# PSUM bank assignment and engine interleaving of the first normalisation with the first two adaptive-modulation chunks

A Trainium2 kernel in raw Bass, reviewed for correctness before it was run.

## The reference

~~~python
import jax, jax.numpy as jnp
from jax import lax
import numpy as np
D_MODEL = 2048
BATCH = 1
SEQ = 128
DEPTH = 1
DEC_BATCH = 1
DEC_SEQ = 128
PAST_LEN = 128
GRID_W = 64
NORM_EPS = 1e-6
M_HEADS = 4
M_QK = 128
M_V = 256
M_CHUNK = 64
M_QK_W = M_HEADS * M_QK
M_V_W = M_HEADS * M_V
M_GATES = 4 * M_HEADS
A_HEADS = 16
A_KV = 4
A_GROUP = A_HEADS // A_KV
A_HD = 64
A_Q_W = A_HEADS * A_HD
A_KV_W = A_KV * A_HD
WINDOW = 128
ROPE_THETA = 10000.0
D_FF = 5632
N_MOD = 9
IN_SIZES = (M_QK_W, M_QK_W, M_V_W, M_V_W, M_GATES, A_Q_W, A_KV_W, A_KV_W, D_MODEL, D_MODEL)
IN_COLS = 2 * M_QK_W + 2 * M_V_W + M_GATES + A_Q_W + 2 * A_KV_W + 2 * D_MODEL
kernel_name = 'hybrid_mlstm_swa_flow_step'
def rms_norm(x, w):
    xf = x.astype(jnp.float32)
    y = xf * lax.rsqrt(jnp.mean(xf * xf, axis=-1, keepdims=True) + NORM_EPS)
    return (y * w.astype(jnp.float32)).astype(x.dtype)
def modulation(cond, ada_w, ada_b):
    mod = jax.nn.silu(cond) @ ada_w + ada_b
    return jnp.split(mod[..., None, :], N_MOD, axis=-1)
def modulate(h, shift, scale):
    return h * (1 + scale) + shift
def swiglu(h, wi, wo):
    g, u = jnp.split(h @ wi, 2, axis=-1)
    return (jax.nn.silu(g) * u) @ wo
def ffn_sublayer(x, shift, scale, gate, norm_w, wi, wo):
    return x + 0.5 * gate * swiglu(modulate(rms_norm(x, norm_w), shift, scale), wi, wo)
def mixer_inputs(x, shift, scale, norm_w, w_in):
    z = modulate(rms_norm(x, norm_w), shift, scale) @ w_in
    idx, acc = [], 0
    for s in IN_SIZES[:-1]:
        acc += s
        idx.append(acc)
    return jnp.split(z, idx, axis=-1)
def rope_1d(x, pos):
    nf = x.shape[-1] // 2
    inv = ROPE_THETA ** (-jnp.arange(nf, dtype=jnp.float32) / nf)
    ang = pos.astype(jnp.float32)[:, None] * inv
    cos = jnp.cos(ang)[:, None, :]
    sin = jnp.sin(ang)[:, None, :]
    xf = x.astype(jnp.float32)
    x1, x2 = xf[..., :nf], xf[..., nf:]
    return jnp.concatenate([x1 * cos - x2 * sin, x1 * sin + x2 * cos], axis=-1).astype(x.dtype)
def axial_rope(x):
    n_tok = x.shape[1]
    rows = n_tok // GRID_W
    row = jnp.repeat(jnp.arange(rows), GRID_W)
    col = jnp.tile(jnp.arange(GRID_W), rows)
    half = A_HD // 2
    return jnp.concatenate([rope_1d(x[..., :half], row), rope_1d(x[..., half:], col)], axis=-1)
def mlstm_scan(q, k, v, ig, lf, C0, n0, m0):
    bsz, nh, n_tok, _ = q.shape
    nc = n_tok // M_CHUNK
    def chunks(a):
        return jnp.moveaxis(a.reshape(a.shape[:2] + (nc, M_CHUNK) + a.shape[3:]), 2, 0)
    tril = jnp.tril(jnp.ones((M_CHUNK, M_CHUNK), dtype=bool))
    def step(carry, inp):
        C, n, m = carry
        qc, kc, vc, ic, fc = inp
        b = jnp.cumsum(fc, axis=-1)
        dmat = jnp.where(tril, b[..., :, None] - b[..., None, :] + ic[..., None, :], -jnp.inf)
        inter = b + m[..., None]
        m_t = jnp.maximum(inter, jnp.max(dmat, axis=-1))
        s = jnp.einsum('bhtd,bhsd->bhts', qc, kc) * jnp.exp(dmat - m_t[..., None])
        decay = jnp.exp(inter - m_t)
        num = jnp.einsum('bhts,bhsv->bhtv', s, vc) + decay[..., None] * jnp.einsum('bhvd,bhtd->bhtv', C, qc)
        den = jnp.sum(s, axis=-1) + decay * jnp.einsum('bhd,bhtd->bht', n, qc)
        h = num / jnp.maximum(jnp.abs(den), jnp.exp(-m_t))[..., None]
        b_last = b[..., -1]
        g = b_last[..., None] - b + ic
        m_new = jnp.maximum(b_last + m, jnp.max(g, axis=-1))
        wk = jnp.exp(g - m_new[..., None])
        carry_decay = jnp.exp(b_last + m - m_new)
        C_new = carry_decay[..., None, None] * C + jnp.einsum('bhsv,bhsd->bhvd', vc * wk[..., None], kc)
        n_new = carry_decay[..., None] * n + jnp.einsum('bhs,bhsd->bhd', wk, kc)
        return (C_new, n_new, m_new), h
    (C, n, m), h = lax.scan(step, (C0, n0, m0), (chunks(q), chunks(k), chunks(v), chunks(ig), chunks(lf)))
    h = jnp.moveaxis(h, 0, 2).reshape(bsz, nh, n_tok, M_V)
    return h, C, n, m
def mlstm_branch(mq, mk, mv, mo, mg, gate_b, norm_w, C0, n0, m0):
    bsz, n_tok, _ = mq.shape
    f32 = jnp.float32
    def heads(a, d):
        return a.reshape(bsz, n_tok, M_HEADS, d).transpose(0, 2, 1, 3).astype(f32)
    q = heads(mq, M_QK) * (M_QK ** -0.5)
    k = heads(mk, M_QK)
    v = heads(mv, M_V)
    g = (mg.astype(f32) + gate_b.astype(f32)).transpose(0, 2, 1)
    i_f, f_f, i_b, f_b = jnp.split(g, 4, axis=1)
    C0, n0, m0 = C0.astype(f32), n0.astype(f32), m0.astype(f32)
    h_f, C_f, n_f, m_f = mlstm_scan(q, k, v, i_f, jax.nn.log_sigmoid(f_f), C0[:, 0], n0[:, 0], m0[:, 0])
    def rev(a):
        return jnp.flip(a, axis=2)
    h_b, C_b, n_b, m_b = mlstm_scan(rev(q), rev(k), rev(v), rev(i_b), rev(jax.nn.log_sigmoid(f_b)),
                                    C0[:, 1], n0[:, 1], m0[:, 1])
    h = h_f + rev(h_b)
    h = h * lax.rsqrt(jnp.mean(h * h, axis=-1, keepdims=True) + NORM_EPS)
    h = h.transpose(0, 2, 1, 3).reshape(bsz, n_tok, M_V_W) * norm_w.astype(f32)
    h = h * jax.nn.sigmoid(mo.astype(f32))
    states = (jnp.stack([C_f, C_b], axis=1), jnp.stack([n_f, n_b], axis=1), jnp.stack([m_f, m_b], axis=1))
    return h.astype(mq.dtype), states
def attn_qkv(aq, ak, av, q_norm_w, k_norm_w):
    bsz, n_tok, _ = aq.shape
    q = rms_norm(aq.reshape(bsz, n_tok, A_HEADS, A_HD), q_norm_w)
    k = rms_norm(ak.reshape(bsz, n_tok, A_KV, A_HD), k_norm_w)
    v = av.reshape(bsz, n_tok, A_KV, A_HD)
    return q, k, v
def context_attention(q, k, v, sink):
    bsz, n_tok = q.shape[:2]
    qg = q.reshape(bsz, n_tok, A_KV, A_GROUP, A_HD)
    s = jnp.einsum('btkgd,bskd->bkgts', qg, k, preferred_element_type=jnp.float32) * (A_HD ** -0.5)
    sk = jnp.broadcast_to(sink.astype(jnp.float32).reshape(1, A_KV, A_GROUP, 1, 1), s.shape[:-1] + (1,))
    p = jax.nn.softmax(jnp.concatenate([s, sk], axis=-1), axis=-1)[..., :-1]
    o = jnp.einsum('bkgts,bskd->btkgd', p.astype(v.dtype), v)
    return o.reshape(bsz, n_tok, A_Q_W)
def latent_attention(q, k, v, ck, cv, sink):
    bsz, n_tok = q.shape[:2]
    W = WINDOW
    nb = n_tok // W
    n_ctx = ck.shape[1]
    qb = q.reshape(bsz, nb, W, A_KV, A_GROUP, A_HD)
    pad = ((0, 0), (W, W), (0, 0), (0, 0))
    kb = jnp.pad(k, pad).reshape(bsz, nb + 2, W, A_KV, A_HD)
    vb = jnp.pad(v, pad).reshape(bsz, nb + 2, W, A_KV, A_HD)
    kw = jnp.concatenate([kb[:, :-2], kb[:, 1:-1], kb[:, 2:]], axis=2)
    vw = jnp.concatenate([vb[:, :-2], vb[:, 1:-1], vb[:, 2:]], axis=2)
    scale = A_HD ** -0.5
    s_loc = jnp.einsum('bnikgd,bnjkd->bkgnij', qb, kw, preferred_element_type=jnp.float32) * scale
    blk = jnp.arange(nb)[:, None, None]
    qpos = blk * W + jnp.arange(W)[None, :, None]
    kpos = (blk - 1) * W + jnp.arange(3 * W)[None, None, :]
    valid = (jnp.abs(kpos - qpos) <= WINDOW) & (kpos >= 0) & (kpos < n_tok)
    s_loc = jnp.where(valid, s_loc, -jnp.inf)
    s_ctx = jnp.einsum('bnikgd,bskd->bkgnis', qb, ck, preferred_element_type=jnp.float32) * scale
    sk = jnp.broadcast_to(sink.astype(jnp.float32).reshape(1, A_KV, A_GROUP, 1, 1, 1), s_loc.shape[:-1] + (1,))
    p = jax.nn.softmax(jnp.concatenate([s_loc, s_ctx, sk], axis=-1), axis=-1)
    p_loc = p[..., :3 * W].astype(v.dtype)
    p_ctx = p[..., 3 * W:3 * W + n_ctx].astype(v.dtype)
    o = jnp.einsum('bkgnij,bnjkd->bnikgd', p_loc, vw) + jnp.einsum('bkgnis,bskd->bnikgd', p_ctx, cv)
    return o.reshape(bsz, n_tok, A_Q_W)
def merge_branches(hm, ha, gm, ga, w_proj_m, w_proj_a, w_out):
    return (jax.nn.sigmoid(gm) * (hm @ w_proj_m) + jax.nn.sigmoid(ga) * (ha @ w_proj_a)) @ w_out
def setup_inputs(seed: int = 0) -> dict:
    key = jax.random.key(seed)
    ks = jax.random.split(key, 40)
    f32 = jnp.float32
    def nrm(k, shape, scale):
        return jax.random.normal(k, shape, f32) * scale
    gate_b = jnp.concatenate([
        nrm(ks[30], (DEPTH, M_HEADS), 0.1),
        3.0 + nrm(ks[31], (DEPTH, M_HEADS), 0.5),
        nrm(ks[32], (DEPTH, M_HEADS), 0.1),
        3.0 + nrm(ks[33], (DEPTH, M_HEADS), 0.5)], axis=-1)
    return {
        'x_prompt': nrm(ks[0], (BATCH, SEQ, D_MODEL), 1.0),
        'x_sample': nrm(ks[1], (DEC_BATCH, DEC_SEQ, D_MODEL), 1.0),
        'cache_attn_k': nrm(ks[2], (DEC_BATCH, DEPTH, PAST_LEN, A_KV, A_HD), 1.0),
        'cache_attn_v': nrm(ks[3], (DEC_BATCH, DEPTH, PAST_LEN, A_KV, A_HD), 1.0),
        'state_mlstm_C': nrm(ks[4], (DEC_BATCH, DEPTH, 2, M_HEADS, M_V, M_QK), 1.0),
        'state_mlstm_n': nrm(ks[5], (DEC_BATCH, DEPTH, 2, M_HEADS, M_QK), 1.0),
        'state_mlstm_m': nrm(ks[6], (DEC_BATCH, DEPTH, 2, M_HEADS), 1.0),
        'c': nrm(ks[7], (DEC_BATCH, D_MODEL), 1.0),
        'c_ctx': nrm(ks[8], (D_MODEL,), 1.0),
        'ada_w': nrm(ks[9], (DEPTH, D_MODEL, N_MOD * D_MODEL), D_MODEL ** -0.5),
        'ada_b': nrm(ks[10], (DEPTH, N_MOD * D_MODEL), 0.01),
        'norm_ffn1_w': 1.0 + nrm(ks[11], (DEPTH, D_MODEL), 0.05),
        'ffn1_wi': nrm(ks[12], (DEPTH, D_MODEL, 2 * D_FF), D_MODEL ** -0.5),
        'ffn1_wo': nrm(ks[13], (DEPTH, D_FF, D_MODEL), D_FF ** -0.5),
        'norm_mix_w': 1.0 + nrm(ks[14], (DEPTH, D_MODEL), 0.05),
        'w_in': nrm(ks[15], (DEPTH, D_MODEL, IN_COLS), D_MODEL ** -0.5),
        'mlstm_gate_b': gate_b,
        'mlstm_norm_w': 1.0 + nrm(ks[16], (DEPTH, M_V_W), 0.05),
        'attn_q_norm_w': 1.0 + nrm(ks[17], (DEPTH, A_HD), 0.05),
        'attn_k_norm_w': 1.0 + nrm(ks[18], (DEPTH, A_HD), 0.05),
        'attn_sink': nrm(ks[19], (DEPTH, A_HEADS), 0.5),
        'w_proj_m': nrm(ks[20], (DEPTH, M_V_W, D_MODEL), M_V_W ** -0.5),
        'w_proj_a': nrm(ks[21], (DEPTH, A_Q_W, D_MODEL), A_Q_W ** -0.5),
        'w_out': nrm(ks[22], (DEPTH, D_MODEL, D_MODEL), D_MODEL ** -0.5),
        'norm_ffn2_w': 1.0 + nrm(ks[23], (DEPTH, D_MODEL), 0.05),
        'ffn2_wi': nrm(ks[24], (DEPTH, D_MODEL, 2 * D_FF), D_MODEL ** -0.5),
        'ffn2_wo': nrm(ks[25], (DEPTH, D_FF, D_MODEL), D_FF ** -0.5),
    }
def reference(x_prompt, x_sample, cache_attn_k, cache_attn_v, state_mlstm_C, state_mlstm_n, state_mlstm_m,
              c, c_ctx, ada_w, ada_b, norm_ffn1_w, ffn1_wi, ffn1_wo, norm_mix_w, w_in, mlstm_gate_b,
              mlstm_norm_w, attn_q_norm_w, attn_k_norm_w, attn_sink, w_proj_m, w_proj_a, w_out,
              norm_ffn2_w, ffn2_wi, ffn2_wo):
    f32 = jnp.float32
    xc = x_prompt
    bp = x_prompt.shape[0]
    zero_C = jnp.zeros((bp, 2, M_HEADS, M_V, M_QK), f32)
    zero_n = jnp.zeros((bp, 2, M_HEADS, M_QK), f32)
    zero_m = jnp.zeros((bp, 2, M_HEADS), f32)
    ks_out, vs_out, Cs_out, ns_out, ms_out = [], [], [], [], []
    for l in range(DEPTH):
        sh1, sc1, g1, sh2, sc2, g2, sh3, sc3, g3 = modulation(c_ctx, ada_w[l], ada_b[l])
        xc = ffn_sublayer(xc, sh1, sc1, g1, norm_ffn1_w[l], ffn1_wi[l], ffn1_wo[l])
        mq, mk, mv, mo, mg, aq, ak, av, gm, ga = mixer_inputs(xc, sh2, sc2, norm_mix_w[l], w_in[l])
        hm, (C_l, n_l, m_l) = mlstm_branch(mq, mk, mv, mo, mg, mlstm_gate_b[l], mlstm_norm_w[l],
                                           zero_C, zero_n, zero_m)
        q, k, v = attn_qkv(aq, ak, av, attn_q_norm_w[l], attn_k_norm_w[l])
        ha = context_attention(q, k, v, attn_sink[l])
        xc = xc + g2 * merge_branches(hm, ha, gm, ga, w_proj_m[l], w_proj_a[l], w_out[l])
        xc = ffn_sublayer(xc, sh3, sc3, g3, norm_ffn2_w[l], ffn2_wi[l], ffn2_wo[l])
        ks_out.append(k)
        vs_out.append(v)
        Cs_out.append(C_l)
        ns_out.append(n_l)
        ms_out.append(m_l)
    y_prompt = xc
    new_attn_k = jnp.stack(ks_out, axis=1)
    new_attn_v = jnp.stack(vs_out, axis=1)
    new_mlstm_C = jnp.stack(Cs_out, axis=1)
    new_mlstm_n = jnp.stack(ns_out, axis=1)
    new_mlstm_m = jnp.stack(ms_out, axis=1)
    xs = x_sample
    for l in range(DEPTH):
        sh1, sc1, g1, sh2, sc2, g2, sh3, sc3, g3 = modulation(c, ada_w[l], ada_b[l])
        xs = ffn_sublayer(xs, sh1, sc1, g1, norm_ffn1_w[l], ffn1_wi[l], ffn1_wo[l])
        mq, mk, mv, mo, mg, aq, ak, av, gm, ga = mixer_inputs(xs, sh2, sc2, norm_mix_w[l], w_in[l])
        hm, _ = mlstm_branch(mq, mk, mv, mo, mg, mlstm_gate_b[l], mlstm_norm_w[l],
                             state_mlstm_C[:, l], state_mlstm_n[:, l], state_mlstm_m[:, l])
        q, k, v = attn_qkv(aq, ak, av, attn_q_norm_w[l], attn_k_norm_w[l])
        q = axial_rope(q)
        k = axial_rope(k)
        ha = latent_attention(q, k, v, cache_attn_k[:, l], cache_attn_v[:, l], attn_sink[l])
        xs = xs + g2 * merge_branches(hm, ha, gm, ga, w_proj_m[l], w_proj_a[l], w_out[l])
        xs = ffn_sublayer(xs, sh3, sc3, g3, norm_ffn2_w[l], ffn2_wi[l], ffn2_wo[l])
    y_sample = xs
    return (y_prompt, y_sample, new_attn_k, new_attn_v, new_mlstm_C, new_mlstm_n, new_mlstm_m)
_drawn_inputs = setup_inputs
def setup_inputs(seed=0):
    import zlib
    import numpy as np
    out = dict(_drawn_inputs(seed))
    spreads = {}
    factors = {'cache_attn_k': 2.826,
     'state_mlstm_n': 6.27,
     'state_mlstm_m': 2.808,
     'norm_ffn1_w': 2.733,
     'mlstm_norm_w': 6.427,
     'attn_q_norm_w': 8.0,
     'attn_sink': 64.0,
     'norm_ffn2_w': 3.252}
    for name, (base, spread) in spreads.items():
        noise = np.random.default_rng([zlib.crc32(name.encode()), seed]).standard_normal(out[name].shape)
        drawn = base * np.exp(spread * noise) if base else spread * noise
        out[name] = __import__('jax').numpy.asarray(drawn.astype(out[name].dtype))
    for name, factor in factors.items():
        out[name] = (out[name] * factor).astype(out[name].dtype)
    return out
~~~

## The kernel before

This version deadlocked:

~~~text
DeadlockException: Deadlock detected!
simulate(): machine quiescent with 14 timeline(s) still parked — deadlock:
  core 0 I-1099: parked on DeviceAcquire { device: Engine { engine: PE, component: WAIT_STAGE }, role: OTHER, parts: DeviceParts { mask: 65535, mode: 0 } }
  core 0 I-1099: parked on SemWait { wait: SyncWait { sync_type: semaphore, id: 138, ant_name: Some("ada_blk_ready"), wait_mode: sem_ge_imm, wait_value: Some(1), wait_reg: None }, receive_overhead_ns: 29 }
  core 0 I-1101: parked on DeviceAcquire { device: Engine { engine: PE, component: WAIT_STAGE }, role: OTHER, parts: DeviceParts { mask: 65535, mode: 0 } }
  core 0 I-166: parked on SemWait { wait: SyncWait { sync_type: semaphore, id: 128, ant_name: Some("ada_used"), wait_mode: sem_ge_imm, wait_value: Some(5), wait_reg: None }, receive_overhead_ns: 0 }
  core 0 I-7495: parked on SemWait { wait: SyncWait { sync_type: semaphore, id: 154, ant_name: Some("norm_ps"), wait_mode: sem_ge_imm, wait_value: Some(6), wait_reg: None }, receive_overhead_ns: 8 }
  core 0 I-7497: parked on DeviceAcquire { device: Engine { engine: Activation, component: WAIT_STAGE }, role: OTHER, parts: DeviceParts { mask: 65535, mode: 0 } }
  core 0 I-7499: parked on DeviceAcquire { device: Engine { engine: Activation, component: WAIT_STAGE }, role: OTHER, parts: DeviceParts { mask: 65535, mode: 0 } }
[cut]
~~~

Parts that the change does not touch are left out, as marked.

~~~python
from contextlib import ExitStack
import numpy as np
import concourse.bass as bass
from concourse import mybir
F32 = mybir.dt.float32
F32R = mybir.dt.float32r
ALU = mybir.AluOpType
ACT = mybir.ActivationFunctionType
AX = mybir.AxisListType
P = 128
D = 2048
KD = D // P
GROUPS = 2
CTX, LAT = 0, 1
TOK = GROUPS * P
CH = 512
NCH = D // CH
D_FF = 5632
FCH = D_FF // CH
MH, MQK, MV = 4, 128, 256
AH, AKV, HD = 16, 4, 64
NMOD = 9
EPS = 1e-6
GRID_W = 64
NEG = -3.0e38
IN_GATES = 2 * MH * MQK + 2 * MH * MV
VW = MV + 1
ZQ, ZK, ZV = 0, MH * MQK, 2 * MH * MQK
ZO = ZV + MH * VW
ZAQ = ZO + MH * MV
ZAK = ZAQ + AH * HD
ZAV = ZAK + AKV * HD
ZW = ZAV + AKV * HD
ZCH = (ZW - MH) // CH
NG = 4 * MH
IN_GM = ZCH * CH + NG
U_F1 = 0
FFN_UNITS = 16 + (FCH - 1) * 24 + 8
U_IN = U_F1 + FFN_UNITS
U_B = U_IN + 32
U_MERGE = U_IN + 8 * ZCH
U_OUT = U_MERGE + 24 * NCH
U_F2 = U_OUT + 8 * NCH
U_END = U_F2 + FFN_UNITS
AHEAD = 3
PAIRS = ((0, 0), (1, 0), (0, 1), (1, 1), (2, 0), (2, 1), (3, 0), (3, 1))
ADDED = 4 * (FCH - 2) + 1
Z_ORDER = (0, 1, 2, 3, 6, 7, 8, 4, 5)
RAW, SPL = 4, 4
SH1, SC1, G1, SH2, SC2, G2, SH3, SC3, G3 = range(NMOD)
ADA_PRE = 8
PRE_CHUNKS = [v * 4 + q for q in range(4) for v in (SC1, SH1)] + [4 * G1]
QT = 6
G_0, U_0, G_1, U_1 = 0, D_FF, CH, CH + D_FF
PRE_TILES = ((0, G_0), (0, U_0), (0, U_1), (1, U_1), (1, G_0), (1, U_0), (0, G_1), (1, G_1),
             (2, G_0), (2, U_0), (2, G_1), (3, G_0), (3, U_0), (3, G_1), (2, U_1), (3, U_1))
Q_UNIT = (0, 6, 16, 22)
PRE_BANKS = {G_0: 0, U_0: 2, G_1: 4, U_1: 4}
VCH = 4 * SC3
VCH1, VCH2 = ADA_PRE + 1, VCH - 1
VEC = 2 * KD
VEC_Z = (FCH - 2) * VEC
VEC_M = VEC_Z + VEC
VEC_O = VEC_M + 3 * VEC
# ... lines 65 to 74 left out
MACS_Z = macs_at(*((v, 2) for v in range(5, 18)), (22, 2), (23, 2), (24, 1), (25, 1))
MACS_M = macs_at(*((v, 2 if v in (1, 3, 4, 6, 8, 9, 11, 13, 14, 16) else 1) for v in range(19)), (20, 1), (21, 1), (22, 1))
MACS_O = macs_at(*((v, 2) for v in (5, 6, 7)), (8, 1), (9, 2), *((v, 2) for v in range(12, 16)), (16, 1), (17, 2), *((v, 2) for v in range(19, 25)))
MACS2 = macs_at(*((v, 1) for v in range(6, 15)), (16, 1), (18, 1), (20, 1), (22, 2), *((v, 1) for v in range(25, 33)), *((v, 2) for v in range(33, 37)), (37, 1), (38, 1))
C_ID, C_SEL, C_TRI, C_MASK, C_COS, C_SIN, C_TWO = 0, 128, 160, 416, 672, 736, 800
C_W = 816
# ... lines 81 to 109 left out
def build(nc, I, O):
    ctx = ExitStack()
    with ctx:
        def sem(name):
            return ctx.enter_context(nc.semaphore(name))
        def sems(name, n):
            return [sem(f"{name}{i}") for i in range(n)]
        BASE = (nc.sbuf_base + 63) // 64 * 64
# ... lines 118 to 130 left out
        W_AT = top[0]
# ... lines 132 to 140 left out
        ROWS = top[0]
# ... lines 142 to 144 left out
        SLOT = top[0]
        acc = place("acc", [P, GROUPS, D])
        AFTER_ACC = top[0]
# ... lines 148 to 154 left out
        Z = place("Z", [P, GROUPS, ZW], at=SLOT)
        SCR = top[0]
        ada_w_sb = place("ada_w_sb", [P, 4, 4, CH])
        AFTER_ADA = top[0]
# ... lines 159 to 167 left out
        AFTER_ROWS = top[0]
        wg_raw = place("wg_raw", [P, KD, NG])
        wg = place("wg", [P, KD, 2, NG], F32R)
        AFTER_WG = top[0]
# ... lines 172 to 174 left out
        END = top[0]
        cache_k = place("cache_k", [P, AKV * HD])
        cache_v = place("cache_v", [P, AKV * HD])
        MN = top[0]
# ... lines 179 to 187 left out
        NC = 2 * GROUPS * MH
# ... lines 189 to 207 left out
        CT = place("CT", [P, 2 * MH, MV + 1], at=SCR + 16480)
# ... lines 209 to 234 left out
        ps = nc.alloc_psum_tensor("ps", [P, 8, CH], F32)
        gate_dram = nc.dram_tensor("gate_dram", (3, KD, GROUPS, P), F32).ap()
# ... lines 237 to 245 left out
        ada_used, ada_rows_done = sem("ada_used"), sem("ada_rows_done")
        ada_sel_done, ada_cols_done = sem("ada_sel_done"), sem("ada_cols_done")
        sumsq_ready, var_ready, root_ready, diag_ready = sem("sumsq_ready"), sem("var_ready"), sem("root_ready"), sem("diag_ready")
        gT_ps, gT_ready, ada_blk_ready, ada_T_done = sem("gT_ps"), sem("gT_ready"), sem("ada_blk_ready"), sem("ada_T_done")
# ... lines 250 to 253 left out
        gate_rows_ps, gate_rows_ready, gate_stored, gate_landed = (
            sem("gate_rows_ps"), sem("gate_rows_ready"), sem("gate_stored"), sem("gate_landed"))
        xn_dve, xn_act = sem("xn_dve"), sem("xn_act")
        norm_ps, xm_ready, xT_hi_ready, xT_lo_ready = sem("norm_ps"), sem("xm_ready"), sem("xT_hi_ready"), sem("xT_lo_ready")
        silu_done, h_done, hT_ps, hT_hi_ready, hT_lo_ready, acc_done = (
# ... lines 259 to 411 left out
        def _(pool):
# ... lines 413 to 466 left out
            HN = AH + AKV
# ... lines 468 to 510 left out
        def _(pe):
            def ada_q(c, q):
                if q == 0:
                    at_least(pe, ada_rows_done, c)
# ... lines 515 to 524 left out
            def ada_acc(c):
                for q in range(4):
                    ada_q(c, q)
            def ada_quarter(i, q):
                t = 2 * (q % 2)
# ... lines 530 to 535 left out
            def vec_T(c, vec, done, bank):
                pe.wait_ge(ada_cols_done, c)
                pe.wait_ge(mac_done, done)
                for g in range(GROUPS):
# ... lines 540 to 542 left out
            def ada_sel(p, c):
                pe.wait_ge(ada_rows_done, p + 1)
                at_least(pe, ada_cols_done, c)
                for b in range(4):
                    mm = pe.matmul(ps[32 * b:32 * b + 32, 7, 0:P], cst[:, C_SEL:C_SEL + 32],
# ... lines 548 to 552 left out
            def norm(s):
                for g in range(GROUPS):
                    pe.wait_ge(diag_ready, 2 * s + g + 1)
                    for j in range(8):
                        if s == 1 and g == 0 and j == 7:
                            pe.wait_ge(acc_done, ADDED + 4)
                        if s == 2 and g == 0 and j == 3:
                            pe.wait_ge(y_read, 1)
                        if g == LAT:
                            pe.wait_ge(xm_act if j % 2 else xm_ready, 4 + 8 * (s - 1) + j // 2 + 1)
                        for b in range(2):
                            k = 2 * j + b
                            mm = pe.matmul(ps[:, j, b * TOK + g * P:b * TOK + (g + 1) * P],
                                           x[:, g, k * P:(k + 1) * P], diag[:, g, :], start=True, stop=True)
                        mm.then_inc(norm_ps, 1)
            def norm0(banks):
                pe.wait_ge(diag_ready, 2)
                for j in banks:
                    for b in range(2):
                        for g in range(GROUPS):
                            k = 2 * j + b
                            mm = pe.matmul(ps[:, j, b * TOK + g * P:b * TOK + (g + 1) * P],
                                           x[:, g, k * P:(k + 1) * P], diag[:, g, :], start=True, stop=True)
                    mm.then_inc(norm_ps, 1)
            def unit(us, ux, hi, lo, kb, banks, first, last, halves=(0, 1), groups=(CTX, LAT)):
                pe.wait_ge(lo_ready, us + ux + 1)
                slot = us % SPL
                for kk in halves:
                    for g in groups:
                        a_hi = hi[:, kb + kk, g * P:(g + 1) * P]
                        a_lo = lo[:, kb + kk, g * P:(g + 1) * P]
                        out = ps[:, banks + g, :]
                        pe.matmul(out, a_hi, w_hi[:, slot, kk, :], start=(first and kk == 0), stop=False)
                        pe.matmul(out, a_hi, w_lo[:, slot, kk, :], start=False, stop=False)
                        mm = pe.matmul(out, a_lo, w_hi[:, slot, kk, :], start=False, stop=(last and kk == 1))
                if 1 in halves and LAT in groups:
                    mm.then_inc(units_done, 1)
                return mm
            def x_chunk(us, ux, banks, between=None, stage=None):
                for k in range(8):
                    if stage is not None:
                        pe.wait_ge(xT_lo_ready, 8 * stage + k + 1)
                        if k == 0:
# ... lines 596 to 604 left out
            def ffn(f, u0, stage):
                def ffn_in(i, us, ux, ada=False):
# ... lines 607 to 612 left out
                    def u_between(k):
                        if ada:
                            if k == 5:
                                ada_quarter(i, 2)
                                ada_quarter(i, 3)
                                pe.wait_ge(ada_cols_done, 2 * i + 5)
                                gate_T((G1,))
                    first = isinstance(i, int) and i == 0
                    if not first:
                        pe.wait_ge(silu_done, FCH * f + i)
                    if ada:
                        pe.wait_ge(ada_cols_done, 2 * i + 4)
                    x_chunk(us, ux, 0, g_between, stage if first else None)
                    if not first:
# ... lines 627 to 644 left out
                def h_transposes(i):
# ... lines 646 to 650 left out
                    for b in range(4):
                        for g in range(GROUPS):
                            mm = pe.transpose(ps[:, 4 + b // 2, (b % 2) * TOK + g * P:(b % 2) * TOK + (g + 1) * P],
                                              h[:, g, b * P:(b + 1) * P], ident)
                    mm.then_inc(hT_ps, 1)
                def prologue():
                    def pre_unit(m, half):
                        q, col = PRE_TILES[m // 2]
                        kb = 4 * q + 2 * (m % 2)
                        pe.wait_ge(xT_lo_ready, kb // 2 + 1)
                        first, last = kb == 0 or (col, kb) == (U_1, KD // 2), kb == KD - 2 or (col, kb) == (U_1, KD // 2 - 2)
                        banks = 2 if col == U_1 and q > 1 else PRE_BANKS[col]
                        return unit(u0 + m, 0, xT_hi, xT_lo, kb, banks, first, last, (half,))
                    def whole(*ms):
                        for m in ms:
                            pre_unit(m, 0)
                            mm = pre_unit(m, 1)
                        return mm
                    def closing(c, m):
                        pre_unit(m, 0)
                        ada_sel(c, c)
                        pre_unit(m, 1)
                        ada_T(c)
                    def change(c):
                        ada_sel(c, c)
                        ada_q(c + 1, 0)
                        ada_T(c)
                    whole(0)
                    pe.wait_ge(xn_dve, 4)
                    ada_q(2, 0)
                    whole(1)
                    ada_q(2, 1)
                    whole(2)
                    ada_q(2, 2)
                    pre_unit(3, 0)
                    ada_q(2, 3)
                    pre_unit(3, 1)
                    pe.wait_ge(xn_act, 4)
                    change(2)
                    for r in range(1, 4):
                        ada_q(3, r)
                    closing(3, 4)
                    whole(5)
                    whole(6, 7)
                    ada_q(4, 0)
                    whole(8)
                    ada_q(4, 1)
                    whole(9)
                    ada_q(4, 2)
                    whole(10)
                    ada_q(4, 3)
                    pre_unit(11, 0)
                    change(4)
                    pre_unit(11, 1)
                    ada_q(5, 1)
                    pe.wait_ge(u1_half_copied, 1)
                    whole(12)
                    ada_q(5, 2)
                    ada_q(5, 3)
                    closing(5, 13)
                    whole(14, 15)
                    whole(16)
                    ada_q(6, 0)
                    whole(17)
                    ada_q(6, 1)
                    whole(18)
                    ada_q(6, 2)
                    pre_unit(19, 0)
                    ada_q(6, 3)
                    pre_unit(19, 1)
                    change(6)
                    for r in range(1, 4):
                        ada_q(7, r)
                    closing(7, 20)
                    whole(21)
# ... lines 726 to 729 left out
                    h_transposes(0)
                    ada_q(ADA_PRE, 0)
                    ada_q(ADA_PRE, 1)
                    whole(30)
                    ada_q(ADA_PRE, 2)
                    ada_q(ADA_PRE, 3)
                    whole(31)
                    ffn_out(0, u0 + 32, 0)
# ... lines 738 to 752 left out
                def last():
# ... lines 754 to 772 left out
                    if f == 0:
                        pe.wait_ge(ada_cols_done, VCH2)
                    for g in range(GROUPS):
                        for m in (6, 7):
# ... lines 777 to 796 left out
                else:
                    with pe.Fori(1, 5) as t:
# ... lines 799 to 801 left out
                        step(2 * t)
                        step(2 * t + 1, between)
                    pe.wait_ge(ada_cols_done, 4 * NMOD)
                    gate_T((G3,))
                last()
            pe.wait_ge(cst_landed, 16)
            pe.wait_ge(rows_landed, 80)
            pe.transpose(ps[:, 7, 0:80], colrows[:, :], cst[0:80, C_ID:C_ID + 80]).then_inc(cols_ps, 1)
            pe.wait_ge(biasrows_landed, 16)
            pe.transpose(ps[:, 5, 0:108], biasrows[:, :], cst[0:108, C_ID:C_ID + 108]).then_inc(cols_ps, 1)
            pe.wait_ge(cond_silu, 1)
            pe.wait_ge(one_ready, 1)
            for r in range(3):
                ada_q(0, r)
            norm0(range(2))
            ada_q(0, 3)
            norm0(range(2, 3))
            pe.wait_ge(biascol_copied, 3)
            ada_sel(0, 0)
            norm0(range(3, 4))
            ada_T(0)
            for r in range(3):
                ada_q(1, r)
                norm0(range(4 + r, 5 + r))
            ada_q(1, 3)
            ada_sel(1, 1)
            ada_T(1)
            pe.wait_ge(ada_cols_done, 2)
            norm0(range(7, 8))
            ffn(0, U_F1, 0)
            norm(1)
            for m in range(2):
                x_chunk(U_IN + 8 * m, 0, 2 * m, None, 1 if m == 0 else None)
            pe.wait_ge(wg_ready, 1)
            for k in range(KD):
                for half, xT in enumerate((xT_hi, xT_lo)):
                    mm = pe.matmul(ps[0:2 * NG, 4, 0:TOK], wg[:, k, :, :].rearrange("p a n -> p (a n)"), xT[:, k, :],
                                   start=(k + half == 0), stop=(k == KD - 1 and half == 1))
            mm.then_inc(gT_ps, 1)
            def gate_values():
                pe.wait_ge(gT_ready, 1)
                pe.wait_ge(consts_landed, 16)
                for g in range(GROUPS):
                    mm = pe.matmul(ps[:, 5, g * NG:(g + 1) * NG], gT[:, g * P:(g + 1) * P], cst[0:2 * NG, C_TWO:C_TWO + NG],
                                   start=True, stop=True)
                mm.then_inc(gates_ps, 1)
            def gate_sums():
                pe.wait_ge(lf_ready, 1)
                for d in range(2):
                    mm = pe.matmul(ps[:, 4, 8 * d:8 * d + 8], cst[:, C_TRI + d * P:C_TRI + (d + 1) * P], lf[:, d, :],
# ... lines 852 to 868 left out
            for v in range(16):
# ... lines 870 to 874 left out
                if v == 1:
                    pe.wait_ge(ada_cols_done, VCH2)
                    gate_T((G2,))
                if v == 4:
# ... lines 879 to 1026 left out
            def mixed_T(j):
# ... lines 1028 to 1036 left out
                for b in range(2):
                    k = 2 * j + b
                    o = ZV + k * P + k // 2 if k < 8 else ZAQ + (k - 8) * P
                    for g in range(GROUPS):
                        mm = pe.transpose(ps[:, (0, 1, 2, 3, 2, 3, 0, 1)[j], b * TOK + g * P:b * TOK + (g + 1) * P],
                                          Z[:, g, o:o + P], ident)
                mm.then_inc(hcT_ps, 1)
            qk_T(0)
            qk_T(1)
            pe.wait_ge(ada_cols_done, VCH)
            for b in range(64):
                k = b % 8
# ... lines 1049 to 1114 left out
            for j in range(8):
# ... lines 1116 to 1122 left out
                for b in range(2):
                    for g in range(GROUPS):
                        k = 2 * j + b
                        mm = pe.transpose(ps[:, j, b * TOK + g * P:b * TOK + (g + 1) * P], mix[:, g, k * P:(k + 1) * P], ident)
                mm.then_inc(mixT_ps, 1)
            for n in range(NCH):
# ... lines 1129 to 1149 left out
        def _(act):
            chain = Chain(act, act_chain)
            def split(us, ux):
# ... lines 1153 to 1158 left out
                half = us % 2
                act.copy(w_hi[:, us % SPL, :, :], raw_w[:, slot, 2 * half:2 * half + 2, :]).then_inc(hi_ready, 1)
            def ada_tile(c, q, t):
                w = I["ada_w"][0].rearrange("(q k p) n -> q p k n", k=4, p=P)[q]
# ... lines 1163 to 1194 left out
            def norm0_quarter(q):
                def hi(j):
                    act.copy(xT_hi[:, 2 * j:2 * j + 2, :], xm[:, 2 * j:2 * j + 2, :]).then_inc(xT_hi_ready, 1)
                split(Q_UNIT[q], 0)
                act.wait_ge(xm_ready, q + 1)
                hi(2 * q)
                act.wait_ge(acol_ready, q + 1)
                act.wait_ge(xn_act, q + 1)
                for b in range(2):
                    for g in range(GROUPS):
                        k = 4 * q + 2 + b
                        ins = act.activation(xm[:, k, g * P:(g + 1) * P], xm[:, k, g * P:(g + 1) * P], ACT.Identity,
                                             scale=acol[:, k, g:g + 1], bias=adacols[:, SH1 * KD + k, g:g + 1])
                ins.then_inc(xm_act, 1)
# ... lines 1209 to 1211 left out
            def norm(s, sh, u0):
                base = 4 + 8 * (s - 1)
                def modulate(j, g):
                    act.wait_ge(norm_ps, norm_done(s, g, j))
                    for b in range(2):
                        k = 2 * j + b
                        ins = act.activation(xm[:, k, g * P:(g + 1) * P], ps[:, j, b * TOK + g * P:b * TOK + (g + 1) * P],
                                             ACT.Identity, scale=acol[:, k, g:g + 1], bias=adacols[:, sh * KD + k, g:g + 1])
                    ins.then_inc(xm_act, 1)
                def hi(j, done):
                    act.wait_ge(xm_act if j % 2 else xm_ready, base + done)
                    act.copy(xT_hi[:, 2 * j:2 * j + 2, :], xm[:, 2 * j:2 * j + 2, :]).then_inc(xT_hi_ready, 1)
                act.wait_ge(acol_ready, s + 4)
                modulate(1, CTX)
# ... lines 1226 to 1246 left out
            def ffn(f, u0):
                def hT_hi_of(i):
                    act.wait_ge(hT_ps, FCH * f + i + 1)
                    act.copy(hT_hi[:].rearrange("p (a b) t -> p a (b t)", a=2), ps[:, 4:6, :]).then_inc(hT_hi_ready, 1)
                def hT2_hi_of_last():
                    act.wait_ge(hT_ps, FCH * (f + 1))
                    act.wait_ge(mac_done, VEC_Z if f == 0 else VEC_F2 + 4 * VEC)
                    act.copy(hT2_hi[:].rearrange("p (a b) t -> p a (b t)", a=2), ps[:, 4:6, :]).then_inc(hT_hi_ready, 1)
                def ffn_in(i, us, ux, ada=False, last=False, g3=None):
                    first = isinstance(i, int) and i == 0
# ... lines 1257 to 1290 left out
                def prologue():
                    for q in range(4):
                        norm0_quarter(q)
                        if q == 0:
                            xn_copy(3)
                        for m in range(Q_UNIT[q] + 2, Q_UNIT[q] + QT):
                            split(u0 + m, 0)
                        if q == 1:
                            act.wait_ge(units_done, u0 + 8)
                            act.copy(u1_half[:], ps[:, 4:6, :]).then_inc(u1_half_copied, 1)
                            for m in range(12, 16):
                                split(u0 + m, 0)
# ... lines 1303 to 1351 left out
            act.dma_start(cst[:, 0:C_TRI], I["consts"][:, 0:C_TRI]).then_inc(cst_landed, 16)
            for n, name in enumerate(("c_ctx", "c", "norm_ffn1_w", "norm_mix_w", "norm_ffn2_w")):
                src = I[name].rearrange("(k p) -> k p", p=P) if len(I[name].shape) == 1 else \
                    I[name].rearrange("a (k p) -> (a k) p", p=P)
                act.dma_start(colrows[16 * n:16 * n + 16, :], src).then_inc(rows_landed, 16)
            act.dma_start(biasrows[:], I["ada_b"][0:1, VCH1 * CH:].rearrange("a (k p) -> (a k) p", p=P)).then_inc(biasrows_landed, 16)
            act.wait_ge(cols_ps, 1)
            act.wait_ge(ctile_zeroed, 1)
            act.activation(ctile[:, :, 0:GROUPS].rearrange("p k g -> p g k"),
                           ps[:, 7, 0:GROUPS * KD].rearrange("p (g k) -> p g k", g=GROUPS),
                           ACT.Silu).then_inc(cond_silu, 1)
            root_table()
            act.wait_ge(x_landed, 32)
            for n in range(NCH):
                for g in range(GROUPS):
                    sumsq(0, n, g)
            for g in range(GROUPS):
                root(0, g)
            def xn_copy(n):
                j = 2 * n + 1
                act.wait_ge(norm_ps, j + 1)
                act.copy(xm[:, 2 * j:2 * j + 2, :].rearrange("p a t -> p (a t)"), ps[:, j, :]).then_inc(xn_act, 1)
            for n in range(3):
                xn_copy(n)
            ffn(0, U_F1)
            norm(1, SH2, U_IN)
            act.wait_ge(wg_landed, 16)
            act.copy(wg[:, :, 0, :], wg_raw[:]).then_inc(wg_hi_ready, 1)
            def evict(n):
                c, banks = Z_ORDER[n], (0, 2, 0, 2, 6, 6, 6, 4, 6)[n]
                act.wait_ge(units_done, U_IN + 8 * n + 8)
                src = ps[:, banks:banks + 2, :]
                if c in (2, 3):
                    o = ZV + 2 * (c - 2) * VW
                    dst = Z[:, :, o:o + 2 * VW].rearrange("p g (h v) -> p g h v", h=2)[:, :, :, 0:MV]
                    src = src.rearrange("p g (h v) -> p g h v", h=2)
                else:
                    o = c * CH + (MH if c > 3 else 0)
                    dst = Z[:, :, o:o + CH]
                act.activation(dst, src, ACT.Sigmoid if c in (4, 5) else ACT.Copy).then_inc(z_copied, 1)
            for v in range(32):
                if v:
                    split(U_IN + v + AHEAD, 0)
                if 1 <= v <= 4:
                    ada_tile(VCH, v - 1, v - 1)
                if v == 10:
                    act.wait_ge(consts_landed, 16)
                    act.copy(ident_r[:], cst[:, C_ID:C_ID + P])
                    act.copy(mask_r[:].rearrange("p d t -> p (d t)"), cst[:, C_MASK:C_MASK + 2 * P]).then_inc(masks_ready, 1)
                if v == 18:
                    act.wait_ge(absf_ready, 1)
# ... lines 1403 to 1421 left out
            def sv_copy(p):
                if p == 0:
                    act.wait_ge(CT_ps, 4)
                for n in range(2 * p, 2 * p + 2):
                    act.wait_ge(sv_ps, n + 1)
                    act.copy(num[:, n, :], ps[:, 2 + n % 2, 0:MV + 1]).then_inc(sv_copied, 1)
            def exps(i):
                act.wait_ge(neg_max_ready, i + 1)
# ... lines 1430 to 1439 left out
            def mixed_hi(j):
                act.wait_ge(hcT_ps, j + 1)
                act.copy(hcT_hi[:, 2 * j:2 * j + 2, :].rearrange("p a t -> p (a t)"),
                         ps[:, (0, 1, 2, 3, 2, 3, 0, 1)[j], :]).then_inc(hcT_hi_ready, 1)
            m_tiles, m_landed = [ada_m[q % 2][:] for q in range(4)], [ada_m_landed[q % 2] for q in range(4)]
            for b in range(64):
# ... lines 1446 to 1448 left out
                if b == 0:
                    for n in range(2):
                        act.wait_ge(qkT_ps, n + 1)
                        act.copy(qkT[:, n, :, :].rearrange("p h t -> p (h t)"), ps[:, n, :]).then_inc(qkT_copied_act, 1)
                if b == 2:
                    for n in range(2):
                        act.wait_ge(CT_ps, n + 1)
                        act.copy(CT[:, 2 * n:2 * n + 2, 0:MV], ps[:, 4 + n, :].rearrange("p (a v) -> p a v", a=2)).then_inc(CT_copied_act, 1)
                if b in (4, 5, 7, 8):
                    decays_of((4, 5, 7, 8).index(b))
                if 6 <= b <= 13:
                    sv_copy(b - 6)
                if b == 15:
                    act.wait_ge(inter_added, 8)
                    for n in range(2):
                        act.wait_ge(state_ps, n + 1)
                        act.copy(c_new[:, 0, 4 * n:4 * n + 4, :].rearrange("p a k -> p (a k)"), ps[:, 2 + n, :]).then_inc(state_copied_act, 1)
                if b in (17, 18):
                    act.wait_ge(den_ready, 1)
# ... lines 1468 to 1480 left out
                if b in (30, 31, 37):
# ... lines 1482 to 1485 left out
                    if b == 37:
                        act.wait_ge(rope_done, 1)
                    act.copy(k_dup[:, n, :, :, :], src.rearrange("p (k d) -> p k d", d=HD).unsqueeze(2).to_broadcast([P, AKV, 2, HD])
                                    ).then_inc(k_dup_ready, 1)
                if b == 38:
                    for n in range(4):
                        act.wait_ge(atT_ps, n + 1)
                        act.copy(qT[:, n // 2, 4 * (n % 2):4 * (n % 2) + 4, :].rearrange("p a t -> p (a t)"),
                                 ps[:, n, :]).then_inc(qT_copied, 1)
                if 41 <= b <= 52:
# ... lines 1496 to 1510 left out
            def blocks_hi(hi, src_ps, done):
                for j in range(8):
                    act.wait_ge(src_ps, j + 1)
                    act.copy(hi[:, 2 * j:2 * j + 2, :].rearrange("p a t -> p (a t)"), ps[:, j, :]).then_inc(done, 1)
            def merge(n, ux):
                for k in range(24):
# ... lines 1517 to 1556 left out
        def _(dve):
# ... lines 1558 to 1577 left out
            def ada_cols(p, c=None):
                dve.wait_ge(ada_T_done, p + 1)
                at = c if c is not None else PRE_CHUNKS[p] if p < ADA_PRE else p
                dve.tensor_copy(adacols[:, bass.ds(4 * at, 4), :],
                                ps[:, 7, P:2 * P].rearrange("p (b x) -> p b x", x=32)[:, :, 0:GROUPS]).then_inc(ada_cols_done, 1)
            def sum_cols(c, n, bank, bias, done=None):
                dve.wait_ge(ada_cols_done, c if done is None else done)
                dve.wait_ge(acc_T_done, n)
                dve.tensor_reduce(small[:, 48:56], ps[:, bank:bank + 2, :].rearrange("p g (b k) -> p (g b) k", k=P), AX.X, ALU.add
                                  ).then_inc(acc_summed, 1)
                dve.wait_ge(acc_summed, n)
                dve.tensor_tensor(adacols[:, bass.ds(4 * c, 4), :], small[:, 48:56].rearrange("p (g b) -> p b g", g=GROUPS),
                                  bias.unsqueeze(2).to_broadcast([P, 4, GROUPS]),
                                  ALU.add).then_inc(ada_cols_done, 1)
            def late_cols(done, bank, c=None):
                c = done if c is None else c
# ... lines 1594 to 1606 left out
                        ins = dve.tensor_scalar(acc[:, g, :], w, scale, None, ALU.mult)
                    else:
                        dve.wait_ge(mac_done, base + n - 1)
                        ins = dve.scalar_tensor_tensor(acc[:, g, :], w, scale, acc[:, g, :], ALU.mult, ALU.add)
                    ins.then_inc(mac_done, 1)
            def scale(s, sc):
                dve.wait_ge(ada_cols_done, 4 * (sc + 1))
                dve.scalar_tensor_tensor(
                    acol[:], adacols[:, sc * KD:(sc + 1) * KD, :], 1.0,
                    normw[:, s, :].unsqueeze(2).to_broadcast([P, KD, GROUPS]), ALU.add, ALU.mult).then_inc(acol_ready, 1)
            def variance(s, g, squares):
                dve.wait_ge(sumsq_ready, 2 * NCH * s + squares)
                chain(dve.tensor_reduce(small[:, 8 + g:9 + g], small[:, 4 * g:4 * g + NCH], AX.X, ALU.add))
                dve.tensor_scalar(small[:, 10 + g:11 + g], small[:, 8 + g:9 + g], 1.0 / D, EPS, ALU.mult, ALU.add).then_inc(var_ready, 1)
            def diagonal(s, g):
                dve.wait_ge(root_ready, 2 * s + g + 1)
                chain(dve.reciprocal(small[:, 14 + g:15 + g], small[:, 12 + g:13 + g]))
                dve.tensor_scalar(diag[:, g, :], ident, small[:, 14 + g:15 + g], None, ALU.mult).then_inc(diag_ready, 1)
            def xn_copy(n):
                j = 2 * n
                dve.wait_ge(norm_ps, j + 1)
                dve.tensor_copy(xm[:, 2 * j:2 * j + 2, :].rearrange("p a t -> p (a t)"), ps[:, j, :]).then_inc(xn_dve, 1)
            def low(j, at):
                dve.wait_ge(xT_hi_ready, at)
                dve.tensor_tensor(xT_lo[:, 2 * j:2 * j + 2, :], xm[:, 2 * j:2 * j + 2, :],
                                  xT_hi[:, 2 * j:2 * j + 2, :].bitcast(F32), ALU.subtract).then_inc(xT_lo_ready, 1)
            def norm0_quarter(q):
                ks = slice(4 * q, 4 * q + 4)
                dve.wait_ge(ada_cols_done, 2 * q + 2)
                dve.scalar_tensor_tensor(
                    acol[:, ks, :], adacols[:, SC1 * KD + 4 * q:SC1 * KD + 4 * q + 4, :], 1.0,
                    normw[:, 0, ks].unsqueeze(2).to_broadcast([P, 4, GROUPS]), ALU.add, ALU.mult).then_inc(acol_ready, 1)
                dve.wait_ge(acol_ready, q + 1)
                dve.wait_ge(xn_dve, q + 1)
                for b in range(2):
                    for g in range(GROUPS):
                        k = 4 * q + b
                        ins = dve.tensor_scalar(xm[:, k, g * P:(g + 1) * P], xm[:, k, g * P:(g + 1) * P],
                                                acol[:, k, g:g + 1], adacols[:, SH1 * KD + k, g:g + 1], ALU.mult, ALU.add)
                ins.then_inc(xm_ready, 1)
                split(Q_UNIT[q], 0)
                low(2 * q, 2 * q + 1)
                if q == 0:
                    xn_copy(3)
                dve.wait_ge(xm_act, q + 1)
                low(2 * q + 1, 2 * q + 2)
                split(Q_UNIT[q] + 1, 0)
            def norm(s, sh, u0):
                def modulate(j, g):
                    dve.wait_ge(norm_ps, norm_done(s, g, j))
                    for b in range(2):
                        k = 2 * j + b
                        ins = dve.tensor_scalar(xm[:, k, g * P:(g + 1) * P], ps[:, j, b * TOK + g * P:b * TOK + (g + 1) * P],
                                                acol[:, k, g:g + 1], adacols[:, sh * KD + k, g:g + 1], ALU.mult, ALU.add)
                    ins.then_inc(xm_ready, 1)
# ... lines 1662 to 1859 left out
            dve.memset(ctile[:, 0, 16:17], 1.0).then_inc(one_ready, 1)
            dve.memset(adacols[:, G1 * KD:(G1 + 1) * KD, :], 0.0)
            dve.memset(m0_row[:], 0.0)
            dve.memset(apad[:], 0.0)
            for t in scan:
                ins = dve.memset(t[:], NEG)
            ins.then_inc(zeroed, 1)
            dve.wait_ge(cols_ps, 1)
            dve.wait_ge(cond_silu, 1)
            dve.tensor_copy(normw[:].rearrange("p s k -> p (s k)"), ps[:, 7, 32:80]).then_inc(biascol_copied, 1)
            dve.wait_ge(cols_ps, 2)
            dve.tensor_copy(biascol1[:], ps[:, 5, 0:72]).then_inc(biascol_copied, 1)
            dve.tensor_copy(biascol[:], ps[:, 5, 72:108]).then_inc(biascol_copied, 1)
            dve.wait_ge(biascol_copied, 3)
            for g in range(GROUPS):
                variance(0, g, 2 * NCH)
            for g in range(GROUPS):
                diagonal(0, g)
            for n in range(2):
                xn_copy(n)
            ada_rows(0, 0, 16)
            xn_copy(2)
            ada_blk(0)
            ada_cols(0)
            ada_rows(1, 1, 16)
            ada_blk(1)
            ada_cols(1)
            ffn(0, U_F1)
            norm(1, SH2, U_IN)
            dve.wait_ge(xT_lo_ready, 16)
            dve.memset(Z[:, :, ZV:ZO].rearrange("p g (h v) -> p g h v", h=MH)[:, :, :, MV:VW], 1.0).then_inc(ones_ready, 1)
            dve.wait_ge(wg_hi_ready, 1)
            dve.tensor_tensor(wg[:, :, 1, :], wg_raw[:], wg[:, :, 0, :].bitcast(F32), ALU.subtract).then_inc(wg_ready, 1)
            H = P // 2
            HN = AH + AKV
            Zqk = Z[:, :, ZAQ:ZAV]
            gate = gates[:].rearrange("p g (d i h) -> p i d g h", d=2, i=2)
            i_pre, f_pre = gate[:, 0], gate[:, 1]
            def by_dgh(t):
                return t.rearrange("p d (g h) -> p d g h", g=GROUPS)
            def gate_values():
                dve.wait_ge(misc_landed, 16 * 10)
                dve.wait_ge(gates_ps, 1)
                chain(dve.tensor_tensor(gates[:], ps[:, 5, 0:GROUPS * NG].rearrange("p (g n) -> p g n", g=GROUPS),
                                        gateb[:].unsqueeze(1).to_broadcast([P, GROUPS, NG]), ALU.add))
                absf_v = absf[:].rearrange("p (d g h) -> p d g h", d=2, g=GROUPS)
# ... lines 1906 to 1939 left out
            for v in range(32):
# ... lines 1941 to 1945 left out
                if v == 16:
                    dve.wait_ge(gT_ps, 1)
                    dve.tensor_copy(gT[:], ps[0:2 * NG, 4, 0:TOK]).then_inc(gT_ready, 1)
                if v == 17:
                    gate_values()
# ... lines 1951 to 2193 left out
INPUTS = ["x_prompt", "x_sample", "cache_attn_k", "cache_attn_v", "state_mlstm_C", "state_mlstm_n", "state_mlstm_m",
# ... lines 2195 to 2197 left out
OUTPUTS = [("y_prompt", (1, P, D)), ("y_sample", (1, P, D)), ("new_attn_k", (1, 1, P, AKV, HD)),
           ("new_attn_v", (1, 1, P, AKV, HD)), ("new_mlstm_C", (1, 1, 2, MH, MV, MQK)),
           ("new_mlstm_n", (1, 1, 2, MH, MQK)), ("new_mlstm_m", (1, 1, 2, MH))]
def kernel(**inputs):
# ... lines 2202 to 2205 left out
    for name in INPUTS + ["consts"]:
        a = np.ascontiguousarray(shape_constants() if name == "consts" else inputs[name])
        arrays[f"in_{name}"] = a
        I[name] = nc.dram_tensor(f"in_{name}", a.shape, F32, kind="ExternalInput").ap()
    for name, shape in OUTPUTS:
        O[name] = nc.dram_tensor(f"out_{name}", shape, F32, kind="ExternalOutput").ap()
# ... lines 2212 to 2215 left out
~~~

## The change

The first RMS normalisation multiplies `x` by a diagonal into PSUM in eight pieces. ScalarE and VectorE copy the pieces raw into `xm` while the first adaptive-modulation chunks are still being computed. The change folds pieces 6 and 7 into banks 4 and 5 once pieces 4 and 5 have been copied out, so banks 6 and 7 stay with the modulation chunks. VectorE's third copy moves behind `ada_cols(0)`, so that TensorE can finish chunk 0 before it issues piece 4. The waits that protect the recycled banks move to just before the FFN prologue first uses those banks.

~~~diff
--- before.py
+++ after.py
@@ -570,9 +570,9 @@
                 for j in banks:
                     for b in range(2):
                         for g in range(GROUPS):
                             k = 2 * j + b
-                            mm = pe.matmul(ps[:, j, b * TOK + g * P:b * TOK + (g + 1) * P],
+                            mm = pe.matmul(ps[:, j - j // 6 * 2, b * TOK + g * P:b * TOK + (g + 1) * P],
                                            x[:, g, k * P:(k + 1) * P], diag[:, g, :], start=True, stop=True)
                     mm.then_inc(norm_ps, 1)
             def unit(us, ux, hi, lo, kb, banks, first, last, halves=(0, 1), groups=(CTX, LAT)):
                 pe.wait_ge(lo_ready, us + ux + 1)
@@ -675,21 +675,21 @@
                         ada_sel(c, c)
                         ada_q(c + 1, 0)
                         ada_T(c)
                     whole(0)
-                    pe.wait_ge(xn_dve, 4)
                     ada_q(2, 0)
                     whole(1)
                     ada_q(2, 1)
                     whole(2)
                     ada_q(2, 2)
                     pre_unit(3, 0)
                     ada_q(2, 3)
                     pre_unit(3, 1)
-                    pe.wait_ge(xn_act, 4)
                     change(2)
                     for r in range(1, 4):
                         ada_q(3, r)
+                    pe.wait_ge(xn_dve, 4)
+                    pe.wait_ge(xn_act, 4)
                     closing(3, 4)
                     whole(5)
                     whole(6, 7)
                     ada_q(4, 0)
@@ -819,16 +819,19 @@
             pe.wait_ge(biascol_copied, 3)
             ada_sel(0, 0)
             norm0(range(3, 4))
             ada_T(0)
-            for r in range(3):
+            for r in range(2):
                 ada_q(1, r)
                 norm0(range(4 + r, 5 + r))
+            ada_q(1, 2)
+            pe.wait_ge(xn_dve, 3)
+            norm0(range(6, 7))
             ada_q(1, 3)
             ada_sel(1, 1)
+            pe.wait_ge(xn_act, 3)
+            norm0(range(7, 8))
             ada_T(1)
-            pe.wait_ge(ada_cols_done, 2)
-            norm0(range(7, 8))
             ffn(0, U_F1, 0)
             norm(1)
             for m in range(2):
                 x_chunk(U_IN + 8 * m, 0, 2 * m, None, 1 if m == 0 else None)
@@ -1369,9 +1372,9 @@
                 root(0, g)
             def xn_copy(n):
                 j = 2 * n + 1
                 act.wait_ge(norm_ps, j + 1)
-                act.copy(xm[:, 2 * j:2 * j + 2, :].rearrange("p a t -> p (a t)"), ps[:, j, :]).then_inc(xn_act, 1)
+                act.copy(xm[:, 2 * j:2 * j + 2, :].rearrange("p a t -> p (a t)"), ps[:, j - j // 6 * 2, :]).then_inc(xn_act, 1)
             for n in range(3):
                 xn_copy(n)
             ffn(0, U_F1)
             norm(1, SH2, U_IN)
@@ -1624,9 +1627,9 @@
                 dve.tensor_scalar(diag[:, g, :], ident, small[:, 14 + g:15 + g], None, ALU.mult).then_inc(diag_ready, 1)
             def xn_copy(n):
                 j = 2 * n
                 dve.wait_ge(norm_ps, j + 1)
-                dve.tensor_copy(xm[:, 2 * j:2 * j + 2, :].rearrange("p a t -> p (a t)"), ps[:, j, :]).then_inc(xn_dve, 1)
+                dve.tensor_copy(xm[:, 2 * j:2 * j + 2, :].rearrange("p a t -> p (a t)"), ps[:, j - j // 6 * 2, :]).then_inc(xn_dve, 1)
             def low(j, at):
                 dve.wait_ge(xT_hi_ready, at)
                 dve.tensor_tensor(xT_lo[:, 2 * j:2 * j + 2, :], xm[:, 2 * j:2 * j + 2, :],
                                   xT_hi[:, 2 * j:2 * j + 2, :].bitcast(F32), ALU.subtract).then_inc(xT_lo_ready, 1)
@@ -1877,11 +1880,11 @@
                 diagonal(0, g)
             for n in range(2):
                 xn_copy(n)
             ada_rows(0, 0, 16)
-            xn_copy(2)
             ada_blk(0)
             ada_cols(0)
+            xn_copy(2)
             ada_rows(1, 1, 16)
             ada_blk(1)
             ada_cols(1)
             ffn(0, U_F1)
~~~

## The check

The check is the build for the chip, then a run in the instruction-level simulator with its race detector on. The run must end, and the outputs must be finite and agree with the reference within bounds. The ways it can end:

A. it passes
B. a data race: two accesses to the same memory (SBUF, PSUM or DRAM) that nothing orders, a PSUM bank conflict among them
C. a semaphore race: a wait that different increments can meet, or an increment or clear that is not ordered with a wait and can change what the wait sees
D. deadlock or hang: instructions wait on each other for ever, whether the build finds the cycle, the simulator stops, or the run times out
E. NaN or inf turns up in an output or on the way
F. wrong values: finite, but they differ from the reference by more than the check allows
G. a read of memory that was never written or still holds another tile's data, or an access out of bounds
H. the build refuses the kernel: no space, an operand or instruction that the hardware rules do not allow, or a check of the builder such as low-precision accumulation
I. the chip stops the program with an error

## The review, before the run

**The old cycle.** VectorE sat in `xn_copy(2)` (`norm_ps` ≥ 5) ahead of `ada_blk(0)`. TensorE sat in `ada_T(0)` (`ada_blk_ready` ≥ 1) ahead of piece 4. VectorE now runs `ada_rows(0, 0, 16)`, `ada_blk(0)`, `ada_cols(0)`, then `xn_copy(2)`.

New trace:
- TensorE issues pieces 0 to 2 around `ada_q(0,3)`. VectorE's first two copies need `norm_ps` ≥ 1 and ≥ 3, both met before `ada_sel(0, 0)` waits on `ada_rows_done`.
- `ada_T(0)` needs only `ada_blk(0)`, which needs only `ada_sel`. Pieces 4 and 5 then bring `norm_ps` to 6.
- `pe.wait_ge(xn_dve, 3)` needs VectorE past `ada_cols(0)` (`ada_T_done` ≥ 1) and `norm_ps` ≥ 5. Both hold.
- `ada_sel(1, 1)` needs `ada_rows(1)`, which follows `xn_copy(2)` and all four `ada_q(1, …)`.
- `pe.wait_ge(xn_act, 3)` needs `norm_ps` ≥ 6, already reached. Piece 7 brings it to 8, and `ada_T(1)` waits only on `ada_blk(1)`.
- The fourth copies need 7 and 8, both issued before `ffn(0, U_F1, 0)`. No cycle remains here.

**Bank index.** `j - j // 6 * 2` gives 0–5, 4, 5 for j = 0–7. Producer and both consumers use the same expression.

**Bank 4.** Piece 4 is read by VectorE's `xn_copy(2)`. Piece 6 overwrites it after `xn_dve` ≥ 3. Its reader is the fourth VectorE copy.

**Bank 5.** The bias transpose is read by VectorE and closed by `pe.wait_ge(biascol_copied, 3)` before piece 5. Piece 7 follows `xn_act` ≥ 3, which means ScalarE has copied pieces 1, 3 and 5.

**Next writers of banks 4 and 5.** `PRE_BANKS` gives banks 4 and 5 to `G_1` and `U_1`. The first such tile is `PRE_TILES[2]`, units 4 and 5, starting in `closing(3, 4)`. Both fourth-copy waits stand immediately before it. Units 0 to 3 use only banks 0–3. Their earlier reads are ordered through `xT_hi_ready` and `xT_lo_ready`.

**Bank 6.** The body of `ada_q` is not shown. The old `xn_dve` ≥ 4 wait before `ada_q(2, 0)`, and the banks taken by units, point to bank 6. Pieces no longer touch it, so dropping that wait is sound. Reuse between chunks is guarded by `at_least(pe, ada_rows_done, c)`. The old order put piece 6 in bank 6 between `ada_q(1,2)` and `ada_q(1,3)`. The Trainium skill's PSUM page says a starting matmul clears the accumulation bits of the whole bank in its quadrants, so the move also removes that damage.

**Bank 7.** Only the column transpose, `ada_sel` and `ada_T` use it here. The removed `pe.wait_ge(ada_cols_done, 2)` protected piece 7's write. `ada_sel(2, 2)` still waits for two columns, and `ada_T(1)` waits for `ada_blk(1)` to have read the bank.

**Counts.** `norm_ps` still gets eight increments, `xn_dve` and `xn_act` four each, all from one engine per semaphore. `acol_ready`, `xm_ready` and `xm_act` still reach 4, which matches the later bases `s + 4` and `4 + 8 * (s - 1)`.

**Prologue liveness.** VectorE's fourth copy precedes `low(1)`, and ScalarE's follows quarter 0. Neither needs a TensorE step behind the moved waits. ScalarE's `split` waits for unit slots come after its fourth copy in order.

**Data and numerics.** Destinations `xm[:, 2*j:2*j+2, :]` are unchanged, and quarter q reads pieces 2q and 2q+1 after the matching copy counts. Each piece fills 512 fp32 columns of one bank. `start=True, stop=True` is set per matmul, so sharing a bank over time needs no carried state. The arithmetic is unchanged.

**Least trust.** The least certain place is the prologue beyond the old deadlock point. The earlier run never reached it, and parts of `ada_q`, the VectorE prologue and the placement of `xm` are hidden. A bank other than 6 in `ada_q`, or an alias of `xm` with something live, could show as a race. Nothing visible points that way.

Chances: A 0.73, B 0.09, C 0.02, D 0.07, E 0.01, F 0.05, G 0.01, H 0.01, I 0.01.

Forecast: A.

## The result

The version passed the check. It also gave the right result on a Trainium2 chip.

## Why

**The cycle that stopped the earlier version.** On TensorE, `ada_T(0)` stood before piece 4 of `norm0`. On VectorE, `xn_copy(2)` stood before `ada_blk(0)`. TensorE at `ada_T(0)` waited for `ada_blk_ready` ≥ 1, which lay behind VectorE's `xn_copy(2)`. That copy waited for `norm_ps` ≥ 5, which only piece 4 raises, and piece 4 lay behind `ada_T(0)`.

The tool message agrees. I-1099 is parked on `ada_blk_ready` with value 1. I-7495 is parked on `norm_ps` with value 6, which is ScalarE's third copy (j = 5, `norm_ps` ≥ j + 1). VectorE's own line is not among those printed, so its place is read from the code.

**Why it is gone.** VectorE now runs `ada_blk(0)` and `ada_cols(0)` before `xn_copy(2)`. Nothing shown that `ada_T(0)` needs lies behind piece 4 any more. Pieces 4 and 5 then bring `norm_ps` to 6, which admits VectorE's third copy (≥ 5) and ScalarE's third copy (≥ 6).

**The new waits close no new cycle.** `pe.wait_ge(xn_dve, 3)` stands after pieces 4 and 5 and after `ada_T(0)`, so everything the third VectorE copy needs has been issued. `pe.wait_ge(xn_act, 3)` likewise stands after piece 5. Asking for `xn_dve` ≥ 4 before piece 6 would have hung, since the fourth copy needs `norm_ps` ≥ 7. So would a wait for `xn_dve` ≥ 3 placed before `ada_T(0)`. Neither was run.

**Banks 4 and 5 are used twice.** `j - j // 6 * 2` sends pieces 6 and 7 to banks 4 and 5. Piece 6 follows the wait on VectorE's third copy, which reads piece 4. Piece 7 follows the wait on ScalarE's third copy, which reads piece 5. Without these waits TensorE could write a bank that is still being copied out.

The same expression stands in `norm0` and in both `xn_copy` functions. Leaving the plain `j` in one reader would have made it read bank 6 or 7, which no longer holds its piece.

**Handover to the FFN.** `PRE_BANKS` gives banks 4 and 5 to `G_1` and `U_1`, and the first such tile is `PRE_TILES[2]`, units 4 and 5. The waits for `xn_dve` ≥ 4 and `xn_act` ≥ 4 stand directly before `closing(3, 4)`. Units 0 to 3 use banks 0 to 3. The two earlier waits for 3 already cover the copies out of those banks: VectorE's first two read banks 0 and 2, ScalarE's first two read banks 1 and 3.

**Bank 7.** The dropped `pe.wait_ge(ada_cols_done, 2)` guarded piece 7's write into bank 7. Piece 7 now goes to bank 5. The next `ada_sel` still has `at_least(pe, ada_cols_done, c)` with c = 2.

**What is not settled.** The change reorders VectorE, folds two banks and moves waits all at once; no run has only one of these. By the lines shown, the VectorE reorder alone breaks the cycle, but that was not run. Which bank `ada_q` accumulates in is not printed, so it stays open whether piece 6 in bank 6 would have damaged chunk 1 in the earlier order.

## On a chip

The check's race detector counts a PSUM bank conflict as a race, and the version passed it. On the chip the stakes are these: by the Trainium skill's PSUM page, two engines on one bank and quadrant at the same time raise an error, and colliding reads mostly return wrong data. Here the result states that the version also gave the right result on a Trainium2 chip, so no such damage showed in that run.

## The review in hindsight

The forecast was right. The deciding step was the trace of the two orders: "`ada_T(0)` needs only `ada_blk(0)`, which needs only `ada_sel`", followed by the check that each new wait is placed after the pieces its copy needs. With the cycle gone, the double use of banks 4 and 5 was closed by matching each piece with the copy of the earlier one.

There is one overstatement, which did not change the result. The review inferred bank 6 for `ada_q` from an old wait and the banks the units take, and marked that as inference. It then wrote as fact that "the move also removes that damage". No run shows such damage.

It also said of banks 0 to 3 that "Their earlier reads are ordered through `xT_hi_ready` and `xT_lo_ready`". That path is longer and leans on each engine's own order, but nothing shows it to be wrong. The new `pe.wait_ge(xn_dve, 3)` and `pe.wait_ge(xn_act, 3)` cover the copies out of those banks directly, before the FFN starts.

## What to carry to other kernels

When two engines interleave two pipelines, write each engine's steps in code order and check that the step which meets each wait does not itself depend, directly or through other engines, on anything that comes after that wait; one copy placed too early was enough here to stop the whole kernel. When PSUM banks are reassigned, check three things together: that the writer and every reader use the same index, that the new occupant waits for the copy of the old one, and that the waits guarding the next owner stand before its first use. Before a wait is dropped, list everything it ordered, the bank it guarded and whatever later steps relied on it in passing, and check that each of these has another order.
